# A change to a kernel

A Trainium2 kernel in Tile. Each change is traced through the code before it is run; then its result is given, and at the end why.

## The inputs

From the reference program:

~~~python
D_MODEL = 1024
BATCH = 1
SEQ = 1024
DEPTH = 1
DEC_BATCH = 1
DEC_SEQ = 2048
PAST_LEN = 128
GRID_W = 64
N_MEM = 256
HEAD_DIM = 64
N_HEADS = 8
N_KV_HEADS = 2
ATTN_W = N_HEADS * HEAD_DIM
KV_W = N_KV_HEADS * HEAD_DIM
POOL_W = 256
POOL_WINDOWS = (2, 4, 8, 16)
POOL_GROUP = POOL_W // len(POOL_WINDOWS)
N_XHEADS = 4
XATTN_W = N_XHEADS * HEAD_DIM
MIX_W = POOL_W + ATTN_W + XATTN_W
IN_W = 2 * POOL_W + 2 * ATTN_W + 2 * KV_W + 2 * XATTN_W
Q_BLOCK = 128
ROPE_THETA = 10000.0
ROPE_PAIRS = HEAD_DIM // 4
EPS = 1e-6
kernel_name = "hybrid_pool_gqa_memory_encoder"
SPLITS = [int(i) for i in np.cumsum([POOL_W, POOL_W, ATTN_W, KV_W, KV_W, ATTN_W, XATTN_W])]
_drawn_inputs = setup_inputs
def setup_inputs(seed: int = 0) -> dict:
    key = jax.random.key(seed)
    ks = jax.random.split(key, 16)
    f32 = jnp.float32
    def gain(k, shape):
        return 1.0 + 0.02 * jax.random.normal(k, shape, f32)
    return {
        "x_prompt": jax.random.normal(ks[0], (BATCH, SEQ, D_MODEL), f32),
        "x_sample": jax.random.normal(ks[1], (DEC_BATCH, DEC_SEQ, D_MODEL), f32),
        "mem_prompt": jax.random.normal(ks[2], (BATCH, N_MEM, D_MODEL), f32),
        "mem_sample": jax.random.normal(ks[3], (DEC_BATCH, N_MEM, D_MODEL), f32),
        "norm_pre": gain(ks[4], (DEPTH, D_MODEL)),
        "norm_post": gain(ks[5], (DEPTH, D_MODEL)),
        "w_in": jax.random.normal(ks[6], (DEPTH, D_MODEL, IN_W), f32) * D_MODEL ** -0.5,
        "pool_w": jax.random.normal(ks[7], (DEPTH, len(POOL_WINDOWS), POOL_GROUP, POOL_GROUP), f32) * POOL_GROUP ** -0.5,
        "pool_scale": 1.0 + 0.1 * jax.random.normal(ks[8], (DEPTH, POOL_W), f32),
        "q_norm": gain(ks[9], (DEPTH, HEAD_DIM)),
        "k_norm": gain(ks[10], (DEPTH, HEAD_DIM)),
        "mem_norm": gain(ks[11], (DEPTH, D_MODEL)),
        "w_mem_kv": jax.random.normal(ks[12], (DEPTH, D_MODEL, 2 * XATTN_W), f32) * D_MODEL ** -0.5,
        "w_out": jax.random.normal(ks[13], (DEPTH, MIX_W, D_MODEL), f32) * MIX_W ** -0.5,
    }
def setup_inputs(seed=0):
    import zlib
    import numpy as np
    out = dict(_drawn_inputs(seed))
    spreads = {}
    factors = {'norm_pre': 2.757, 'norm_post': 3.824, 'q_norm': 8.0, 'k_norm': 8.0, 'mem_norm': 8.0}
    for name, (base, spread) in spreads.items():
        noise = np.random.default_rng([zlib.crc32(name.encode()), seed]).standard_normal(out[name].shape)
        drawn = base * np.exp(spread * noise) if base else spread * noise
        out[name] = __import__('jax').numpy.asarray(drawn.astype(out[name].dtype))
    for name, factor in factors.items():
        out[name] = (out[name] * factor).astype(out[name].dtype)
    return out
~~~

## The kernel

This version passes the check below. Parts that the changes do not touch are left out, as marked.

~~~python
from contextlib import ExitStack
import concourse.bass as bass
import concourse.tile as tile
from concourse import mybir
from concourse.masks import make_identity
F32 = mybir.dt.float32
F32R = mybir.dt.float32r
AF = mybir.ActivationFunctionType
ALU = mybir.AluOpType
AX = mybir.AxisListType
PSUM = bass.MemoryType.PSUM
DRAM = bass.MemoryType.DRAM
D = 1024
NC = D // 128
EPS = 1e-6
NMEM = 256
SEQS = (("prompt", 1024), ("sample", 2048))
WINDOWS = (2, 4, 8, 16)
def encoder(ctx, tc, I, O):
    nc = tc.nc
    dram = ctx.enter_context(tc.tile_pool(name="scratch", bufs=1, space=DRAM))
    def scratch(name, shape):
        return dram.tile(shape, F32, name=name, tag=name)
    blocks = [(s, b) for s, (_, T) in enumerate(SEQS) for b in range(T // 512)]
    DQ = {}
    DQX = {}
    DG = {}
# ... lines 28 to 32 left out
        for kind in range(4):
            DG[s, b, kind] = scratch(f"dg{s}_{b}_{kind}", [128, 4, 2, 128])
    DP = [scratch(f"dp{s}", [128, 2, T]) for s, (_, T) in enumerate(SEQS)]
    DK = [scratch(f"dk{s}", [2, 3, 64, T]) for s, (_, T) in enumerate(SEQS)]
    DV = [scratch(f"dv{s}", [2, 128, T // 128, 64]) for s, (_, T) in enumerate(SEQS)]
    DKM = scratch("dkm", [2, 2, 64, 2, 2, NMEM])
    DVM = [scratch(f"dvm{s}", [128, 2, 4, 64]) for s in range(2)]
    const = ctx.enter_context(tc.tile_pool(name="const", bufs=1))
    ident = const.tile([128, 128], F32, name="ident")
    make_identity(nc, ident)
    mhalf = const.tile([128, 8], F32, name="mhalf")
    nc.vector.memset(mhalf, -0.5)
    def rsqrt(pool, ss, n, count, tag):
        r = pool.tile([128, n], F32, name="rs", tag=tag)
        nc.vector.tensor_scalar(out=r, in0=ss, scalar1=1.0 / count, scalar2=EPS,
                                op0=ALU.mult, op1=ALU.add)
        nc.gpsimd.tensor_tensor(out=r, in0=r, in1=mhalf[:, 0:n], op=ALU.pow)
        return r
    def split(hi, lo, src):
        nc.scalar.copy(out=hi, in_=src)
        nc.vector.tensor_tensor(out=lo, in0=src, in1=hi.bitcast(F32), op=ALU.subtract)
    KH, DH, DL, V = [], [], [], []
    K2, lanes32, rows64 = [], [], []
    def open_early():
        for kind in range(2):
            KH.append(early.tile([128, 2048], F32R, name=f"KH{kind}"))
        DH.append(early.tile([128, 2048], F32R, name="DH0"))
        DL.append(early.tile([128, 2048], F32R, name="DL0"))
        K2.append(early.tile([128, 2, 2, NMEM], F32R, name="K2"))
        lanes32.extend(early.tile([128, 32], F32, name=f"top{n}") for n in range(2))
        rows64.extend(early.tile([128, 512], F32R, name=f"rows{n}") for n in range(2))
        for t in lanes32:
            nc.vector.memset(t, 0.0)
        for t in rows64:
            nc.vector.memset(t.bitcast(F32), 0.0)
    has_K, has_V = set(), set()
    def load_K(s, kind, tiles, which):
        if (s, kind, which) in has_K:
            return
        has_K.add((s, kind, which))
        if kind == 2:
            nc.sync.dma_start(out=K2[0].bitcast(F32), in_=DKM[s].rearrange("j d c x m -> (j d) c x m"))
            return
        for h in range(2):
            for a in range(0, SEQS[s][1], 1024):
                nc.sync.dma_start(out=tiles[kind][64 * h:64 * h + 64, a:a + 1024].bitcast(F32),
                                  in_=DK[s][kind][which, :, a:a + 1024])
    def load_V(s, kind):
        has_V.add((s, kind))
        if kind == 2:
            nc.sync.dma_start(out=V[2], in_=DVM[s])
            return
        for a in range(0, SEQS[s][1] // 128, 8):
            nc.sync.dma_start(out=V[kind][:, a:a + 8], in_=DV[s][kind][:, a:a + 8])
    raws = {}
    def load_w_out(c):
        raws[c] = dbl.tile([128, D], F32, name="raw", tag=("y", "xr")[c % 2], bufs=1)
        nc.sync.dma_start(out=raws[c], in_=I["w_out"][0, 128 * c:128 * c + 128])
    def split_w_out(c):
        raw = raws.pop(c)
        nc.scalar.copy(out=wo_hi[:, c], in_=raw)
        nc.gpsimd.tensor_tensor(out=wo_lo[:, c], in0=raw, in1=wo_hi[:, c].bitcast(F32), op=ALU.subtract)
    def load_npost():
        nc.sync.dma_start(out=npost, in_=I["norm_post"].broadcast_to([128, D]))
    def lanes_to_rows(t, name):
        r = early.tile([128, 32], F32, name="rows32", tag=f"r{name}", bufs=2)
        nc.vector.transpose(out=r, in_=t)
        return r
    BASE = (2, 4, 6)
    class Group:
        def __init__(self, n, s, p, kind):
            self.n, self.s, self.p, self.kind = n, s, p, kind
            T = SEQS[s][1]
            self.chunks = 2 if kind == 2 else T // 128
            self.parts = 1 if kind == 2 else T // 512
            self.pieces = [(0, j) for j in range(2)] if kind == 2 else \
                [(a, lane) for a in range(self.parts) for lane in range(4)]
            self.P, self.S = {}, {}
        def load(self):
            s, p, kind = self.s, self.p, self.kind
            load_K(s, kind, KH, 0)
            self.q = early.tile([128, 2, 512], F32R, name="q", tag="q", bufs=4)
            src = DQX[s, p // 2][p % 2].rearrange("j d x c q -> (j d) x (c q)") if kind == 2 else \
                DQ[s, p, kind].rearrange("j d x t i q -> (j d) x (t i q)")
            nc.sync.dma_start(out=self.q.bitcast(F32), in_=src)
            self.top = lanes32[self.n % 2]
            self.rows = rows64[self.n % 2]
            if self.parts > 1:
                self.nb = early.tile([128, self.parts, 8], F32, name="nb", tag="nb", bufs=2)
        def load_late(self):
            s, p, kind = self.s, self.p, self.kind
            if (s, kind) not in has_V:
                load_V(s, kind)
            self.gate = dbl.tile([128, 2, 2, 128], F32, name="gate", tag="gate", bufs=4)
            g = DG[s, p // 2, 1 + kind][:, 2 * p % 4:2 * p % 4 + 2]
            if kind < 2:
                nc.sync.dma_start(out=self.gate, in_=g)
                return
            for i in range(2):
                nc.sync.dma_start(out=self.gate[:, i], in_=g[:, :, i])
        def largest(self, n):
            a, lane = self.pieces[n]
            S = psn.tile([128, 1024], F32, name="N", tag="N")
            if self.kind == 2:
                for x in range(2):
                    for j in range(2):
                        h = slice(64 * j, 64 * j + 64)
                        nc.tensor.matmul(S[:, 512 * j + 256 * x:512 * j + 256 * x + 256],
                                         lhsT=self.q[h, 0, 256 * lane + 128 * x:256 * lane + 128 * x + 128],
                                         rhs=K2[0][h, lane, 0], start=True, stop=True)
                S = S.rearrange("p (j x k) -> p j x k", j=2, x=2)
                out = self.top[:, 0:8].rearrange("p (j i x) -> p j i x", j=2, i=2)[:, :, lane]
            else:
                for j in range(2):
                    h = slice(64 * j, 64 * j + 64)
                    nc.tensor.matmul(S[:, 512 * j:512 * j + 512],
                                     lhsT=self.q[h, 0, 128 * lane:128 * lane + 128],
                                     rhs=KH[self.kind][h, 512 * a:512 * a + 512], start=True, stop=True)
                S = S.rearrange("p (j k) -> p j k", j=2)
                out = self.nb[:, a].rearrange("p (j i) -> p j i", j=2)[:, :, lane]
            nc.vector.tensor_reduce(out=out, in_=S, axis=AX.X, op=ALU.max, negate=True)
            if n == len(self.pieces) - 1:
                self.shift()
        def shift(self):
            if self.parts > 1:
                nc.vector.tensor_reduce(out=self.top[:, 0:8], in_=self.nb.rearrange("p a i -> p i a"),
                                        axis=AX.X, op=ALU.min)
                load_K(self.s, self.kind, DH, 1)
                load_K(self.s, self.kind, DL, 2)
            r = lanes_to_rows(self.top, "top")
            for j in range(2):
                row = self.rows[64 * j:64 * j + 1].rearrange("o (i b r) -> o i b r", b=4, r=32)
                for b in range(4):
                    nc.sync.dma_start(out=row[:, :, b].bitcast(F32), in_=r[32 * b + 4 * j:32 * b + 4 * j + 4])
        def weights(self, k):
            self.P[k] = dbl.tile([128, 2, 512], F32, name="P", tag="P", bufs=PBUFS)
            halves = [(slice(64 * j, 64 * j + 64), 512 * j) for j in range(2)]
            keys = slice(128 * k, 128 * k + 128)
            if k < 2:
                self.S[k] = pss.tile([128, 1024], F32, name="S", tag="S")
                for h, at in halves:
                    nc.tensor.matmul(self.S[k][:, at:at + 512], lhsT=ones_r[h], rhs=self.rows[h],
                                     start=True, stop=False, skip_group_check=True)
            S = self.S[k % 2]
            for n, (kx, qx) in enumerate(((0, 0), (0, 1), (1, 0))):
                for i in range(2 if self.kind == 2 else 1):
                    x, w = (256 * i, 256) if self.kind == 2 else (0, 512)
                    for h, at in halves:
                        K = K2[0][h, i, kx, keys] if self.kind == 2 else (DH, DL)[kx][self.kind][h, keys]
                        nc.tensor.matmul(S[:, at + x:at + x + w], lhsT=K, rhs=self.q[h, qx, x:x + w],
                                         start=False, stop=n == 2, skip_group_check=True)
            nc.scalar.activation(out=self.P[k].rearrange("p j q -> p (j q)"), in_=S, func=AF.Exp)
        def sums(self, k):
            if k == 0:
                return
            if k == 1:
                self.z = dbl.tile([128, 2, 512], F32, name="z", tag="z")
            flat = "p j q -> p (j q)"
            z, P = self.z.rearrange(flat), self.P[k].rearrange(flat)
            a = self.P[0].rearrange(flat) if k == 1 else z
            cut = CUT[self.s]
            if cut:
                nc.gpsimd.tensor_tensor(out=z[:, :cut], in0=a[:, :cut], in1=P[:, :cut], op=ALU.add)
            nc.vector.tensor_tensor(out=z[:, cut:], in0=a[:, cut:], in1=P[:, cut:], op=ALU.add)
        def values(self, ks):
            if ks[0] == 0:
                self.acc = psa.tile([128, 512], F32, name="acc", tag="acc")
            for k in ks:
                P = self.P.pop(k)
                for i in range(2 if self.kind == 2 else 1):
                    x = slice(256 * i, 256 * i + 256) if self.kind == 2 else slice(0, 512)
                    for j in range(2):
                        v = V[2][:, k, 2 * i + j] if self.kind == 2 else V[self.kind][:, k]
                        nc.tensor.matmul(self.acc[64 * j:64 * j + 64, x], lhsT=v, rhs=P[:, j, x],
                                         start=(k, i) == (0, 0), stop=k == self.chunks - 1,
                                         skip_group_check=True)
        def totals(self):
            self.zt = psa.tile([128, 512], F32, name="acc", tag="acc")
            for q in range(4):
                nc.tensor.matmul(self.zt[32 * q:32 * q + 32, 0:256], lhsT=ones,
                                 rhs=self.z[:, q // 2, 256 * (q % 2):256 * (q % 2) + 256],
                                 start=True, stop=True)
        def take(self):
            self.o = self.gate.rearrange("p i t q -> p (i t q)")
            nc.vector.tensor_tensor(out=self.o, in0=self.acc, in1=self.o, op=ALU.mult)
        def inverse(self):
            r = dbl.tile([128, 8, 32], F32, name="rz", tag="rz", bufs=1)
            nc.vector.transpose(out=r.rearrange("p b r -> p (b r)"), in_=self.zt[:, 0:256])
            one = dbl.tile([128, 8], F32, name="ro", tag="ro", bufs=1)
            nc.vector.reciprocal(out=one, in_=r[:, :, 0])
            nc.vector.tensor_copy(out=r, in_=one.unsqueeze(2).broadcast_to([128, 8, 32]))
            self.gz = dbl.tile([128, 512], F32, name="gz", tag="gz")
            back = self.gz[:, 0:256]
            nc.vector.transpose(out=back, in_=r.rearrange("p b r -> p (b r)"))
            rows = dram.tile([4, 256], F32, name="rows", tag="rows", bufs=4)
            nc.sync.dma_start(out=rows, in_=back[0:128:32])
            for j in range(2):
                src = rows[2 * j:2 * j + 2].rearrange("l q -> (l q)").unsqueeze(0)
                nc.sync.dma_start(out=self.gz[64 * j:64 * j + 64], in_=src.broadcast_to([64, 512]))
        def mix_out(self, slot, pair):
            store_mix(slot, pair, BASE[self.kind], self.o, self.gz,
                      "p (t c q) -> p c t q" if self.kind < 2 else "p (c t q) -> p c t q")
    def store_mix(slot, pair, c, a, b, v="p (c t q) -> p c t q"):
        a, b = a.rearrange(v, c=2, t=2), b.rearrange(v, c=2, t=2)
        e = nc.vector if pair.last else nc.gpsimd
        e.tensor_tensor(out=a, in0=a, in1=b, op=ALU.mult)
        def high():
            nc.scalar.copy(out=pair.parts()[0][:, c:c + 2], in_=a)
        def low():
            hi, lo = [m[:, c:c + 2] for m in pair.parts()]
            e.tensor_tensor(out=lo, in0=a, in1=hi.bitcast(F32), op=ALU.subtract)
        free = max(slot, pair.free)
        at(free + 0.4, high)
        at(free + 0.6, low)
    class Pair:
        def __init__(self, s, p):
            self.s, self.p = s, p
            self.last = (s, p) == (0, SEQS[0][1] // 256 - 1)
            self.mix = None
        def load_pool(self):
            s, p = self.s, self.p
            t = 2 * p % 4
            self.g = own.tile([128, 2, 2, 128], F32, name="pg", tag="pg")
            self.u = own.tile([128, 2, 256], F32, name="pu", tag="pu")
            for c in range(2):
                nc.sync.dma_start(out=self.g[:, c], in_=DG[s, p // 2, 0][:, t:t + 2, c])
            nc.sync.dma_start(out=self.u, in_=DP[s][:, :, 256 * p:256 * p + 256])
        def parts(self):
            if self.mix is None:
                self.mix = [own.tile([128, NC, 2, 128], F32R, name="mix", tag=f"mix{hl}") for hl in range(2)]
            return self.mix
        def pool(self, slot):
            store_mix(slot, self, 0, self.u.rearrange("p c q -> p (c q)"),
                      self.g.rearrange("p c t q -> p (c t q)"))
        def todo(self):
            tiles = [Output(self, x) for x in range(2)]
            order = (0, 1, 2, 3, 6, 7, 4, 5)
            if self.last:
                return [(o, h, c, c == order[0], c == order[-1]) for cs in (order[:6], order[6:])
                        for o in tiles for h in range(2) for c in cs]
            out = []
            for o in tiles:
                for h in range(2):
                    out += [(o, h, c, c == order[0], c == order[-1]) for c in order]
            return out
    class Output:
        def __init__(self, pair, x):
            self.pair, self.x, self.last = pair, x, pair.last
            self.s, self.t = pair.s, 2 * pair.p + x
            self.both = None
        def start(self):
            s, t = self.s, self.t
            tag = dict(tag="P", bufs=PBUFS) if self.last else dict(tag="xr", bufs=1)
            self.xr = dbl.tile([128, D], F32, name="xr", **tag)
            nc.sync.dma_start(out=self.xr, in_=I[("x_prompt", "x_sample")[s]][0, 128 * t:128 * t + 128])
            tag = dict(tag="P", bufs=PBUFS) if self.last else dict(tag="y", bufs=1)
            self.y = dbl.tile([128, D], F32, name="y", **tag)
            self.ss = dbl.tile([128, 2], F32, name="ssy", tag="ssy")
        def piece(self, h, c, first, final):
            if self.last:
                if self.both is None:
                    self.start()
                    self.both = pss.tile([128, 1024], F32, name="S", tag="S")
                ps = self.both[:, 512 * h:512 * h + 512]
            else:
                if first:
                    self.ps = pso.tile([128, 512], F32, name="py", tag="py")
                ps = self.ps
            mh, ml = [m[:, c, self.x] for m in self.pair.mix]
            cols = slice(512 * h, 512 * h + 512)
            nc.tensor.matmul(ps, lhsT=mh, rhs=wo_hi[:, c, cols], start=first, stop=False)
            nc.tensor.matmul(ps, lhsT=mh, rhs=wo_lo[:, c, cols], start=False, stop=False)
            nc.tensor.matmul(ps, lhsT=ml, rhs=wo_hi[:, c, cols], start=False, stop=final)
        def half_out(self, h):
            if not self.last:
                if h == 0:
                    self.start()
                nc.scalar.copy(out=self.y[:, 512 * h:512 * h + 512], in_=self.ps)
        def square(self, h):
            junk = own.tile([128, 512], mybir.dt.bfloat16, name="junk2", tag="junk2")
            src = self.both if self.last else self.y
            nc.scalar.activation(out=junk, in_=src[:, 512 * h:512 * h + 512], func=AF.Square,
                                 accum_out=self.ss[:, h:h + 1])
        def norm(self):
            s1 = dbl.tile([128, 1], F32, name="s1", tag="s1")
            nc.vector.tensor_tensor(out=s1, in0=self.ss[:, 0:1], in1=self.ss[:, 1:2], op=ALU.add)
            self.r = rsqrt(dbl, s1, 1, D, "rsy")
        def out(self):
            s, t, x, y = self.s, self.t, self.xr, self.y
            n = 2 if self.last else 1
            for h in range(n):
                c = slice(D // n * h, D // n * h + D // n)
                nc.vector.scalar_tensor_tensor(out=y[:, c], in0=(self.both if self.last else y)[:, c],
                                               scalar=self.r[:, 0:1], in1=npost[:, c],
                                               op0=ALU.mult, op1=ALU.mult)
                (nc.vector if h else nc.gpsimd).tensor_tensor(out=x[:, c], in0=x[:, c], in1=y[:, c], op=ALU.add)
                nc.sync.dma_start(out=O[("y_prompt", "y_sample")[s]][0, 128 * t:128 * t + 128, c],
                                  in_=x[:, c])
    CUT = (0, 512)
    HOLD = (12, 21)
    LEAD, PBUFS = 1, 5
    pairs = [Pair(s, p) for s in (1, 0) for p in range(SEQS[s][1] // 256)]
    groups = []
    for pair in pairs:
        kinds = (2, 0, 1) if pair is pairs[0] else (0, 2, 1)
        pair.groups = [Group(len(groups) + n, pair.s, pair.p, kind) for n, kind in enumerate(kinds)]
        groups += pair.groups
    turns = [(g, k) for g in groups for k in range(0, g.chunks, 2)]
    later = {}
    def at(turn, f, *args):
        later.setdefault(round(turn, 2), []).append((f, args))
    def due(turn):
        for f, args in later.pop(round(turn, 2), ()):
            f(*args)
    first = {}
    for n, (g, k) in enumerate(turns):
        first.setdefault(g, n)
    fill, until = [], [0]
    def open_fill(pair, turn):
        fill.extend(pair.todo())
        n = pairs.index(pair) + 1
        until[0] = first[pairs[n].groups[0]] + HOLD[pairs[n].s] if n < len(pairs) else turn
    for pair in pairs:
        ends = [first[g] + g.chunks // 2 - 1 for g in pair.groups]
        at(min(ends), pair.load_pool)
        pair.free = 6 if pair is pairs[0] else first[pair.groups[0]] + HOLD[pair.s]
        at(min(ends) + 2, pair.pool, min(ends) + 2)
        for g in pair.groups:
            wait = first[g] + g.chunks // 2 + 2
            at(wait + 0.6, g.mix_out, wait + 1, pair)
        at(max(max(ends) + 5, pair.free + 1), open_fill, pair, max(max(ends) + 5, pair.free + 1))
    value_runs, sums_at = {}, {}
    for g in groups:
        n, c = first[g], g.chunks // 2
        at(n + 0.2, g.load_late)
        for k in range(c):
            value_runs[n + k + 1] = g, [2 * k, 2 * k + 1]
        at(n + c + 0.6, g.take)
        sums_at[n + c + 1] = g
    for c in range(NC):
        at(2 + c, load_w_out, c)
        at(3 + c + 0.6, split_w_out, c)
    at(4 + NC, load_npost)
    looks, n = {}, len(turns)
    left = {g: list(range(len(g.pieces))) for g in groups}
    while any(left.values()):
        n -= 1
        for _ in range(2):
            able = [g for g in groups if left[g] and first[g] - LEAD > n]
            if able:
                looks.setdefault(n, []).insert(0, (able[0], left[able[0]].pop()))
    ahead = [x for n in sorted(looks) if n < 0 for x in looks[n]]
    loads = {}
    for n in looks:
        for g, k in looks[n]:
            if k == 0:
                loads.setdefault(max(n - 2, -1), []).append(g)
    def look(turn):
        if looks.get(turn):
            g, n = looks[turn].pop(0)
            g.largest(n)
    order = {mybir.EngineType.PE, mybir.EngineType.Activation, mybir.EngineType.DVE,
             mybir.EngineType.Pool}
    def look_ahead():
        if ahead:
            g, n = ahead.pop(0)
            g.largest(n)
    with ExitStack() as p1:
        one = p1.enter_context(tc.tile_pool(name="p1one", bufs=1))
        two = p1.enter_context(tc.tile_pool(name="p1two", bufs=2))
        big = p1.enter_context(tc.tile_pool(name="p1big", bufs=2))
        front = ExitStack()
        fone = front.enter_context(tc.tile_pool(name="p1fone", bufs=1, side="right"))
        ftwo = front.enter_context(tc.tile_pool(name="p1ftwo", bufs=2, side="right"))
        heads, heads2 = ExitStack(), ExitStack()
        pst = heads.enter_context(tc.tile_pool(name="pst", bufs=2, space=PSUM, side="right"))
        psz = p1.enter_context(tc.tile_pool(name="psz", bufs=4, space=PSUM))
        SB = [("mem", 0, 1, 0)] + [("tok", s, 2, 2 * i) for s, (_, T) in enumerate(SEQS)
                                   for i in range(T // 1024)]
        def rows(sb, blk, i):
            kind, s, _, b0 = SB[sb]
            if kind == "mem":
                return I[("mem_prompt", "mem_sample")[i // 2]][0, 128 * (i % 2):128 * (i % 2) + 128]
            t = 512 * (b0 + blk) + 128 * i
            return I[("x_prompt", "x_sample")[s]][0, t:t + 128]
        gains = {}
        def hT_block(sb, blk):
            kind = SB[sb][0]
            hi = big.tile([128, NC, 512], F32R, name="hT_hi", tag="hT_hi")
            lo = big.tile([128, NC, 512], F32R, name="hT_lo", tag="hT_lo")
            for i in range(4):
                x = ftwo.tile([128, D], F32, name="x", tag="x", bufs=4)
                nc.sync.dma_start(out=x, in_=rows(sb, blk, i))
                if kind not in gains:
                    gains[kind] = fone.tile([128, D], F32, name="gain", tag="gain")
                    src = I["mem_norm" if kind == "mem" else "norm_pre"]
                    nc.sync.dma_start(out=gains[kind], in_=src.broadcast_to([128, D]))
                junk = fone.tile([128, D], mybir.dt.bfloat16, name="junk", tag="junk")
                ss = ftwo.tile([128, 1], F32, name="ss", tag="ss")
                nc.scalar.activation(out=junk, in_=x, func=AF.Square, accum_out=ss)
                r = rsqrt(ftwo, ss, 1, D, "rsx")
                nc.vector.scalar_tensor_tensor(out=x, in0=x, scalar=r[:, 0:1], in1=gains[kind],
                                               op0=ALU.mult, op1=ALU.mult)
                for half in range(2):
                    pt = pst.tile([128, 4, 128], F32, name="pt", tag="pt")
                    for c in range(4):
                        cc = 4 * half + c
                        nc.tensor.transpose(out=pt[:, c], in_=x[:, 128 * cc:128 * cc + 128],
                                            identity=ident)
                    cs = slice(4 * half, 4 * half + 4)
                    split(hi[:, cs, 128 * i:128 * i + 128], lo[:, cs, 128 * i:128 * i + 128], pt)
            return hi, lo
        def weights(src, pieces, cuts=1):
            n = sum(w for _, w in pieces)
            raw = big.tile([128, NC, 384], F32, name="wraw", tag="wraw", bufs=1)
            hi = big.tile([128, NC, 384], F32R, name="w_hi", tag="w_hi")
            lo = big.tile([128, NC, 384], F32R, name="w_lo", tag="w_lo")
            for q in range(cuts):
                cs, at = slice(NC // cuts * q, NC // cuts * (q + 1)), 0
                for start, w in pieces:
                    cols = src[:, start:start + w].rearrange("(c p) f -> p c f", p=128)
                    nc.sync.dma_start(out=raw[:, cs, at:at + w], in_=cols[:, cs])
                    at += w
                split(hi[:, cs, 0:n], lo[:, cs, 0:n], raw[:, cs, 0:n])
            return hi, lo
        def product(ps, terms, beside=lambda: None):
            n = len(terms)
            for c, (sh, sl, mh, ml) in enumerate(terms):
                nc.tensor.matmul(ps, lhsT=sh, rhs=mh, start=c == 0, stop=False)
                nc.tensor.matmul(ps, lhsT=sh, rhs=ml, start=False, stop=False)
                nc.tensor.matmul(ps, lhsT=sl, rhs=mh, start=False, stop=c == n - 1)
                if c % 2:
                    beside()
        def natural(hT, w, i, col, width):
            ps = psz.tile([128, 512], F32, name="pz", tag="pz")
            tk = slice(128 * i, 128 * i + 128)
            product(ps[:, 0:width], [(hT[0][:, c, tk], hT[1][:, c, tk],
                                      w[0][:, c, col:col + width], w[1][:, c, col:col + width])
                                     for c in range(NC)])
            return ps[:, 0:width]
        def transposed(hT, w, col, *beside):
            ps = psz.tile([128, 512], F32, name="pz", tag="pz")
            f = slice(col, col + 128)
            product(ps, [(w[0][:, c, f], w[1][:, c, f], hT[0][:, c], hT[1][:, c]) for c in range(NC)], *beside)
            return ps
        NTT = SEQS[1][1] // 128
        def rope_tables():
            out = []
            raw = [ftwo.tile([128, NTT, 64], F32, name="ropec", tag="ropec", bufs=1),
                   ftwo.tile([128, NTT, 64], F32, name="ropes", tag="ropes", bufs=1)]
            for r, key in zip(raw, ("rope_c", "rope_s")):
                nc.sync.dma_start(out=r, in_=I[key])
            for key in ("k_norm", "q_norm"):
                g = fone.tile([128, 2, 64], F32, name="hg", tag="hg" + key)
# ... lines 487 to 495 left out
                for j in range(2):
                    if key == "q_norm":
                        t = raw[j]
                    else:
                        t = fone.tile([128, NTT, 64], F32, name="ropek", tag=f"ropek{j}")
# ... lines 501 to 506 left out
        def norm_rope(ps, parts, tt):
            n = sum(h for h, _ in parts)
            w = 64 * n
            z = ftwo.tile([128, 384], F32, name="z", tag="z")
            sq = ftwo.tile([128, 384], F32, name="sq", tag="sq")
            t1 = ftwo.tile([128, 384], F32, name="t1", tag="t1")
            nc.scalar.copy(out=z[:, 0:w], in_=ps[:, 0:w])
            nc.scalar.activation(out=sq[:, 0:w], in_=ps[:, 0:w], func=AF.Square)
            ss = ftwo.tile([128, 6], F32, name="ssh", tag="ssh")
# ... lines 516 to 540 left out
        steps = [fone.tile([128, 128], F32, name=f"kprev{n}") for n in range(2)]
        def heads_transposed(src, npair, keys=None):
            pt = pst.tile([128, 4, 128], F32, name="ptq", tag="ptq")
            for c in range(npair):
                nc.tensor.transpose(out=pt[:, c], in_=src[:, 128 * c:128 * c + 128], identity=ident)
            o = ftwo.tile([128, 2, 3, 128], F32R, name="qst", tag="qst")
            split(o[:, 0, 0:npair], o[:, 1, 0:npair], pt[:, 0:npair])
            if keys is not None:
                old = steps[keys % 2]
                d = pt[:, 1]
                if keys > 1:
                    d = ftwo.tile([128, 128], F32, name="kstep", tag="kstep")
# ... lines 553 to 556 left out
        def store_heads(o, c, dst, j):
            nc.sync.dma_start(out=dst, in_=o[64 * j:64 * j + 64, :, c].bitcast(F32))
        def group_n0(s, b, hT, w):
            for i in range(4):
                tt = 4 * b + i
                ps = natural(hT, w, i, 0, 384)
                o = heads_transposed(norm_rope(ps, [(6, rope["q"])], tt), 3)
                for j in range(2):
                    nc.sync.dma_start(
                        out=DQ[s, tt // 2, 0][j, :, :, tt % 2],
                        in_=o[64 * j:64 * j + 64, :, 0:2].bitcast(F32))
                    store_heads(o, 2, DQ[s, tt // 2, 1][j, :, :, tt % 2, 0], j)
        def group_n1(s, b, hT, w):
            if not rope:
                rope.update(zip("qk", rope_tables()))
            for i in range(4):
                tt = 4 * b + i
                ps = natural(hT, w, i, 0, 384)
                vst = ftwo.tile([128, 2, 64], F32, name="vst", tag="vst")
# ... lines 576 to 583 left out
        poolw = one.tile([128, 2, 128], F32, name="poolw")
        pscale = one.tile([128, 2], F32, name="pscale")
        invw = one.tile([128, 2], F32, name="invw")
        edge = one.tile([128, 2, 16], F32, name="edge")
        def pool_constants():
            nc.vector.memset(poolw, 0.0)
            nc.sync.dma_start(out=edge, in_=I["pool_edge"])
            for g in range(4):
                p = slice(64 * (g % 2), 64 * (g % 2) + 64)
                nc.sync.dma_start(out=poolw[p, g // 2, 64 * (g % 2):64 * (g % 2) + 64],
                                  in_=I["pool_w"][0, g])
                nc.vector.memset(invw[p, g // 2:g // 2 + 1], 1.0 / WINDOWS[g])
            nc.sync.dma_start(out=pscale, in_=I["pool_scale"][0].rearrange("(c p) -> p c", p=128))
        pool_state = {}
        def pool_chunk(s, b, c, ps):
            if not pool_state:
                pool_constants()
            T = SEQS[s][1]
            first, last = b == 0, 512 * (b + 1) == T
            L = 512 + 32
            u = two.tile([128, L], F32, name="u", tag=f"u{c}")
# ... lines 605 to 613 left out
            s2 = one.tile([128, L], F32, name="s2", tag="s2")
            s4 = one.tile([128, L], F32, name="s4", tag="s4")
            sm = one.tile([128, L], F32, name="sm", tag="sm")
            def add(out, a, sh, lo, hi, rows_):
                nc.gpsimd.tensor_tensor(out=out[rows_, lo:hi], in0=a[rows_, lo - sh[0]:hi - sh[0]],
                                        in1=a[rows_, lo + sh[1]:hi + sh[1]], op=ALU.add)
# ... lines 620 to 641 left out
            while at < hi:
                n = min(512, hi - at)
                pm = pst.tile([128, 512], F32, name="pm", tag="ptq")
# ... lines 645 to 651 left out
        def gate_chunk(s, b, kind, c, ps):
            g = big.tile([128, 512], F32, name="gst", tag="gst")
            nc.scalar.activation(out=g, in_=ps, func=AF.Silu)
            nc.sync.dma_start(out=DG[s, b, kind][:, :, c],
                              in_=g.rearrange("p (i t) -> p i t", t=128))
        def qx_chunk(s, b, c, ps):
            o = big.tile([128, 2, 512], F32R, name="qxst", tag="qxst", bufs=1)
            split(o[:, 0], o[:, 1], ps)
            for j in range(2):
                for hl in range(2):
                    nc.sync.dma_start(
                        out=DQX[s, b][:, j, :, hl, c].rearrange("p d q -> d p q"),
                        in_=o[64 * j:64 * j + 64, hl].rearrange("d (p q) -> d p q", p=2).bitcast(F32))
        CH = [(0, pool_chunk, (0,)), (128, pool_chunk, (1,)),
# ... lines 666 to 669 left out
        def chunks_group(chunks):
            def run(s, b, hT, w, *beside):
                for k, (_, f, args) in enumerate(chunks):
                    f(s, b, *args, transposed(hT, w, 128 * k, *beside))
            pieces = []
            for col, _, _ in chunks:
                if pieces and pieces[-1][0] + pieces[-1][1] == col:
                    pieces[-1] = (pieces[-1][0], pieces[-1][1] + 128)
                else:
                    pieces.append((col, 128))
            return pieces, run
        w_in = I["w_in"][0]
        w_mem = I["w_mem_kv"][0]
# ... lines 683 to 685 left out
        def mem_k(s, b, hT, w):
            for c in range(2):
                ps = transposed(hT, w, 128 * c)
                o = big.tile([128, 2, 512], F32R, name="qxst", tag="qxst", bufs=1)
                nc.vector.tensor_scalar(out=ps, in0=ps, scalar1=0.125, scalar2=None, op0=ALU.mult)
                split(o[:, 0], o[:, 1], ps)
                for j in range(2):
                    for hl in range(2):
                        nc.sync.dma_start(
                            out=DKM[:, j, :, c, hl].rearrange("s d m -> d s m"),
                            in_=o[64 * j:64 * j + 64, hl].rearrange("d (s m) -> d s m", s=2).bitcast(F32))
        def mem_v(s, b, hT, w):
            for i in range(4):
                ps = natural(hT, w, i, 0, 256).rearrange("p (h d) -> p h d", d=64)
                vst = ftwo.tile([128, 4, 64], F32, name="vmst", tag="vmst", bufs=1)
                nc.scalar.copy(out=vst, in_=ps)
                nc.sync.dma_start(out=DVM[i // 2][:, i % 2], in_=vst)
        mem_groups = [(w_mem, [(256, 256)], mem_v), (w_mem, [(0, 256)], mem_k)]
        def groups_of(sb):
            return mem_groups if SB[sb][0] == "mem" else tok_groups
        def first_weights(sb):
            src, pieces, _ = groups_of(sb)[0]
            return weights(src, pieces, cuts=2 if sb == 0 else 1)
        cur = [hT_block(0, 0)]
        nxt_w = first_weights(0)
        rope = {}
        early = psn = None
        for sb, (kind, s, nb, b0) in enumerate(SB):
            groups = groups_of(sb)
            nxt = []
            for gi, (src, pieces, run) in enumerate(groups):
                w = nxt_w
                if gi + 1 < len(groups):
                    nxt_w = weights(groups[gi + 1][0], groups[gi + 1][1])
                elif sb + 1 < len(SB):
                    nxt_w = first_weights(sb + 1)
                final = gi + 1 == len(groups)
                last = sb + 1 == len(SB)
                if last and gi == 3:
                    front.close()
                    early = ctx.enter_context(tc.tile_pool(name="early", bufs=1, side="right", reuse_waits="tile"))
                    open_early()
                    for g in loads.pop(-1):
                        g.load()
                if last and gi == 3:
                    heads.close()
                    psn = heads2.enter_context(tc.tile_pool(name="psn", bufs=2, space=PSUM, side="right", reuse_waits="tile"))
                for blk in range(nb):
                    if kind == "mem" and gi == 0 and blk == 0:
                        nxt.append(hT_block(sb + 1, 0))
                    if last and final:
                        with tc.manual_schedule(engines={mybir.EngineType.PE}):
                            run(s, b0 + blk, cur[blk], w, look_ahead)
                    else:
                        run(s, b0 + blk, cur[blk], w)
                    if final and sb + 1 < len(SB) and len(nxt) < SB[sb + 1][2]:
                        nxt.append(hT_block(sb + 1, len(nxt)))
            cur = nxt
    heads2.close()
    def pool(name, bufs, space=bass.MemoryType.SB):
        return ctx.enter_context(tc.tile_pool(name=name, bufs=bufs, space=space, reuse_waits="tile"))
    own = pool("p2one", 1)
    dbl = pool("p2two", 2)
    psn = pool("psn2", 1, PSUM)
    pss = pool("pss", 2, PSUM)
    psa = pool("psa", 1, PSUM)
    pso = pool("pso", 1, PSUM)
    ones = own.tile([128, 32], F32, name="ones")
    nc.vector.memset(ones, 1.0)
    ones_r = own.tile([128, 128], F32R, name="ones_r")
    nc.vector.memset(ones_r.bitcast(F32), 1.0)
    DH.append(own.tile([128, 2048], F32R, name="DH1"))
    DL.append(own.tile([128, 2048], F32R, name="DL1"))
    V += [own.tile([128, 16, 64], F32, name=f"V{kind}") for kind in range(2)]
    V.append(own.tile([128, 2, 4, 64], F32, name="V2"))
    wo_hi = own.tile([128, NC, D], F32R, name="wo_hi")
    wo_lo = own.tile([128, NC, D], F32R, name="wo_lo")
    npost = own.tile([128, D], F32, name="npost")
    def project(turn):
        n = -(-len(fill) // max(1, until[0] - turn)) if fill else 0
        for _ in range(n):
            out, h, c, start, final = fill.pop(0)
            out.piece(h, c, start, final)
            if final:
                if h == 0 and not out.last:
                    for m in sorted(later):
                        for x in [x for x in later[m] if x[0].__name__ in ("square", "norm", "out")]:
                            later[m].remove(x)
                            x[0](*x[1])
                out.half_out(h)
                at(turn + 0.6, out.square, h)
                if h == 1:
                    at(turn + 1, out.norm)
                    at(turn + 1.6, out.out)
                yield
        yield
    with tc.manual_schedule(engines=order):
        turn = 0
        while turn < len(turns) or later or fill:
            g, k = turns[turn] if turn < len(turns) else (None, 0)
            before, kb = turns[turn - 1] if 0 < turn <= len(turns) else (None, 0)
            for x in loads.get(turn, ()):
                x.load()
            due(turn)
            look(turn)
            if before:
                before.sums(kb + 1)
            due(turn + 0.2)
            if g:
                g.weights(k)
                g.weights(k + 1)
            look(turn)
            if turn in sums_at:
                sums_at[turn].totals()
                sums_at[turn].inverse()
            if g:
                g.sums(k)
            due(turn + 0.4)
            pieces = project(turn)
            if turn in sums_at or (fill and until[0] > turn):
                next(pieces)
            if turn in value_runs:
                h, ks = value_runs[turn]
                h.values(ks)
            for _ in pieces:
                pass
            due(turn + 0.6)
            turn += 1
_INS = ("x_prompt", "x_sample", "mem_prompt", "mem_sample", "norm_pre", "norm_post", "w_in", "pool_w",
        "pool_scale", "q_norm", "k_norm", "mem_norm", "w_mem_kv", "w_out")
def _shape_constants():
    import numpy as np
    T = SEQS[1][1]
    freqs = np.power(np.float32(10000.0), -np.arange(16, dtype=np.float32) / np.float32(16))
    t = np.arange(T)
    row = (t // 64).astype(np.float32)[:, None] * freqs
    col = (t % 64).astype(np.float32)[:, None] * freqs
    c = np.concatenate([np.cos(row), np.cos(row), np.cos(col), np.cos(col)], axis=1)
    s = np.concatenate([-np.sin(row), np.sin(row), -np.sin(col), np.sin(col)], axis=1)
    edge = np.ones((128, 2, 16), np.float32)
    for g, w in enumerate(WINDOWS):
        p = slice(64 * (g % 2), 64 * (g % 2) + 64)
        for i in range(8):
            edge[p, g // 2, i] = w / (i + w - w // 2 - max(0, i - w // 2))
            e = i - 8
            edge[p, g // 2, 8 + i] = w / (min(0, e + w - w // 2) - (e - w // 2))
    c, s = [np.ascontiguousarray(x.astype(np.float32).reshape(T // 128, 128, 64).transpose(1, 0, 2))
            for x in (c, s)]
    return {"rope_c": c, "rope_s": s, "pool_edge": edge}
def kernel(**inputs):
    import numpy as np
# ... lines 837 to 841 left out
    I = {n: nc.dram_tensor(n, a.shape, mybir.dt.from_np(a.dtype), kind="ExternalInput").ap()
         for n, a in arrays.items()}
    O = {"y_" + n: nc.dram_tensor("y_" + n, (1, T, D), F32, kind="ExternalOutput").ap() for n, T in SEQS}
    with tile.TileContext(nc, schedule_with_timeline_sim=True) as tc, ExitStack() as ctx:
        encoder(ctx, tc, I, O)
    r = run_bass_kernel_spmd(nc, [arrays], core_ids=[0])
    return tuple(r.results[0]["y_" + n] for n, _ in SEQS)
~~~

## The check

Each version is built for the chip and then run in the instruction-level simulator with its race detector on. The run must end, and the outputs must be finite and agree with the reference within bounds. A version can fail by a data race, a semaphore race, a deadlock, NaN or inf, wrong values, a read of memory that it has not written, or a refusal by the build. The simulator fills memory that was never written with NaN and refuses most reads of bytes that still belong to an earlier tile. Tile gives a tile its slot at its first write; tiles of one tag take their slots in the order in which the code first writes them, while other ready work may be reordered; a deadlock over slots is found when the kernel is built. The race detector takes semaphore waits and drains, with what follows from them, as order. Queue order serves between TensorE's matmuls and transposes, except in the row-tile case below; on another engine it does not order a compute instruction's write after an earlier compute instruction's read, whatever the distance. It also counts as data races, when nothing orders them, two engines on one PSUM bank and 32-partition quadrant, reads included; two matmuls from different row tiles of one tiling mode into one bank and quadrant; and two Pool instructions in which different Q7 cores both read or both write the same 16 partitions, the cores being counted from each operand's start partition. A wait on an engine's compute instruction covers its earlier compute instructions. Most reads of SBUF or PSUM bytes last written under another tensor's name are refused, padding included.

## Change 1, to the kernel above

~~~diff
--- before.py
+++ after.py
@@ -198,7 +198,7 @@
             if ks[0] == 0:
                 self.acc = psa.tile([128, 512], F32, name="acc", tag="acc")
             for k in ks:
-                P = self.P.pop(k)
+                P = self.P[k]
                 for i in range(2 if self.kind == 2 else 1):
                     x = slice(256 * i, 256 * i + 256) if self.kind == 2 else slice(0, 512)
                     for j in range(2):
@@ -207,7 +207,8 @@
                                          start=(k, i) == (0, 0), stop=k == self.chunks - 1,
                                          skip_group_check=True)
         def totals(self):
-            self.zt = psa.tile([128, 512], F32, name="acc", tag="acc")
+            self.zt = pso.tile([128, 512], F32, name="py", tag="py") if self.kind == 2 else \
+                psa.tile([128, 512], F32, name="acc", tag="acc")
             for q in range(4):
                 nc.tensor.matmul(self.zt[32 * q:32 * q + 32, 0:256], lhsT=ones,
                                  rhs=self.z[:, q // 2, 256 * (q % 2):256 * (q % 2) + 256],
@@ -215,9 +216,11 @@
         def take(self):
             self.o = self.gate.rearrange("p i t q -> p (i t q)")
             nc.vector.tensor_tensor(out=self.o, in0=self.acc, in1=self.o, op=ALU.mult)
+        def turned(self):
+            self.r = dbl.tile([128, 8, 32], F32, name="rz", tag="rz", bufs=1)
+            nc.vector.transpose(out=self.r.rearrange("p b r -> p (b r)"), in_=self.zt[:, 0:256])
         def inverse(self):
-            r = dbl.tile([128, 8, 32], F32, name="rz", tag="rz", bufs=1)
-            nc.vector.transpose(out=r.rearrange("p b r -> p (b r)"), in_=self.zt[:, 0:256])
+            r = self.r
             one = dbl.tile([128, 8], F32, name="ro", tag="ro", bufs=1)
             nc.vector.reciprocal(out=one, in_=r[:, :, 0])
             nc.vector.tensor_copy(out=r, in_=one.unsqueeze(2).broadcast_to([128, 8, 32]))
@@ -242,8 +245,8 @@
             hi, lo = [m[:, c:c + 2] for m in pair.parts()]
             e.tensor_tensor(out=lo, in0=a, in1=hi.bitcast(F32), op=ALU.subtract)
         free = max(slot, pair.free)
-        at(free + 0.4, high)
-        at(free + 0.6, low)
+        at(free + 0.6, high)
+        at(free + 1, low)
     class Pair:
         def __init__(self, s, p):
             self.s, self.p = s, p
@@ -258,7 +261,9 @@
                 nc.sync.dma_start(out=self.g[:, c], in_=DG[s, p // 2, 0][:, t:t + 2, c])
             nc.sync.dma_start(out=self.u, in_=DP[s][:, :, 256 * p:256 * p + 256])
         def parts(self):
-            if self.mix is None:
+            if self.mix is None and self.last:
+                self.mix = [K[0].rearrange("p (c x q) -> p c x q", c=NC, x=2) for K in (DH, DL)]
+            elif self.mix is None:
                 self.mix = [own.tile([128, NC, 2, 128], F32R, name="mix", tag=f"mix{hl}") for hl in range(2)]
             return self.mix
         def pool(self, slot):
@@ -317,19 +322,18 @@
             s1 = dbl.tile([128, 1], F32, name="s1", tag="s1")
             nc.vector.tensor_tensor(out=s1, in0=self.ss[:, 0:1], in1=self.ss[:, 1:2], op=ALU.add)
             self.r = rsqrt(dbl, s1, 1, D, "rsy")
-        def out(self):
+        def out(self, h):
             s, t, x, y = self.s, self.t, self.xr, self.y
-            n = 2 if self.last else 1
-            for h in range(n):
-                c = slice(D // n * h, D // n * h + D // n)
-                nc.vector.scalar_tensor_tensor(out=y[:, c], in0=(self.both if self.last else y)[:, c],
-                                               scalar=self.r[:, 0:1], in1=npost[:, c],
-                                               op0=ALU.mult, op1=ALU.mult)
-                (nc.vector if h else nc.gpsimd).tensor_tensor(out=x[:, c], in0=x[:, c], in1=y[:, c], op=ALU.add)
-                nc.sync.dma_start(out=O[("y_prompt", "y_sample")[s]][0, 128 * t:128 * t + 128, c],
-                                  in_=x[:, c])
+            c = slice(512 * h, 512 * h + 512)
+            nc.vector.scalar_tensor_tensor(out=y[:, c], in0=(self.both if self.last else y)[:, c],
+                                           scalar=self.r[:, 0:1], in1=npost[:, c],
+                                           op0=ALU.mult, op1=ALU.mult)
+            e = nc.vector if h and self.last else nc.gpsimd
+            e.tensor_tensor(out=x[:, c], in0=x[:, c], in1=y[:, c], op=ALU.add)
+            nc.sync.dma_start(out=O[("y_prompt", "y_sample")[s]][0, 128 * t:128 * t + 128, c],
+                              in_=x[:, c])
     CUT = (0, 512)
-    HOLD = (12, 21)
+    HOLD, PIECES = (13, 21), (8, 4)
     LEAD, PBUFS = 1, 5
     pairs = [Pair(s, p) for s in (1, 0) for p in range(SEQS[s][1] // 256)]
     groups = []
@@ -347,32 +351,33 @@
     first = {}
     for n, (g, k) in enumerate(turns):
         first.setdefault(g, n)
-    fill, until = [], [0]
-    def open_fill(pair, turn):
+    fill = []
+    def open_fill(pair):
         fill.extend(pair.todo())
-        n = pairs.index(pair) + 1
-        until[0] = first[pairs[n].groups[0]] + HOLD[pairs[n].s] if n < len(pairs) else turn
     for pair in pairs:
         ends = [first[g] + g.chunks // 2 - 1 for g in pair.groups]
         at(min(ends), pair.load_pool)
-        pair.free = 6 if pair is pairs[0] else first[pair.groups[0]] + HOLD[pair.s]
+        pair.free = first[pair.groups[0]] + (6 if pair is pairs[0] or pair.last else HOLD[pair.s])
         at(min(ends) + 2, pair.pool, min(ends) + 2)
         for g in pair.groups:
             wait = first[g] + g.chunks // 2 + 2
             at(wait + 0.6, g.mix_out, wait + 1, pair)
-        at(max(max(ends) + 5, pair.free + 1), open_fill, pair, max(max(ends) + 5, pair.free + 1))
+        at(max(max(ends) + 5, pair.free + 2), open_fill, pair)
     value_runs, sums_at = {}, {}
     for g in groups:
         n, c = first[g], g.chunks // 2
         at(n + 0.2, g.load_late)
-        for k in range(c):
-            value_runs[n + k + 1] = g, [2 * k, 2 * k + 1]
-        at(n + c + 0.6, g.take)
-        sums_at[n + c + 1] = g
+        for k in range(0, c, 2):
+            value_runs[n + k + 1] = g, list(range(2 * k, min(2 * k + 4, 2 * c)))
+        end = max(n + c, n + 2)
+        at(end + 0.1, g.take)
+        sums_at[n + c] = g
+        at(n + c + 1.1, g.turned)
+        at(n + c + 1.4, g.inverse)
     for c in range(NC):
-        at(2 + c, load_w_out, c)
-        at(3 + c + 0.6, split_w_out, c)
-    at(4 + NC, load_npost)
+        at(2 + 2 * c, load_w_out, c)
+        at(3 + 2 * c + 0.4, split_w_out, c)
+    at(4 + 2 * NC, load_npost)
     looks, n = {}, len(turns)
     left = {g: list(range(len(g.pieces))) for g in groups}
     while any(left.values()):
@@ -386,7 +391,7 @@
     for n in looks:
         for g, k in looks[n]:
             if k == 0:
-                loads.setdefault(max(n - 2, -1), []).append(g)
+                loads.setdefault(max(n - 3, -1), []).append(g)
     def look(turn):
         if looks.get(turn):
             g, n = looks[turn].pop(0)
@@ -762,8 +767,9 @@
     wo_lo = own.tile([128, NC, D], F32R, name="wo_lo")
     npost = own.tile([128, D], F32, name="npost")
     def project(turn):
-        n = -(-len(fill) // max(1, until[0] - turn)) if fill else 0
-        for _ in range(n):
+        if turn in value_runs or not fill:
+            return
+        for _ in range(PIECES[turns[turn][0].s] if turn < len(turns) else 8):
             out, h, c, start, final = fill.pop(0)
             out.piece(h, c, start, final)
             if final:
@@ -775,10 +781,10 @@
                 out.half_out(h)
                 at(turn + 0.6, out.square, h)
                 if h == 1:
-                    at(turn + 1, out.norm)
-                    at(turn + 1.6, out.out)
-                yield
-        yield
+                    at(turn + 1.2, out.norm)
+                    at(turn + 1.4, out.out, 0)
+                    at(turn + 2.4, out.out, 1)
+                break
     with tc.manual_schedule(engines=order):
         turn = 0
         while turn < len(turns) or later or fill:
@@ -788,6 +794,7 @@
                 x.load()
             due(turn)
             look(turn)
+            due(turn + 0.1)
             if before:
                 before.sums(kb + 1)
             due(turn + 0.2)
@@ -795,20 +802,15 @@
                 g.weights(k)
                 g.weights(k + 1)
             look(turn)
-            if turn in sums_at:
-                sums_at[turn].totals()
-                sums_at[turn].inverse()
             if g:
                 g.sums(k)
             due(turn + 0.4)
-            pieces = project(turn)
-            if turn in sums_at or (fill and until[0] > turn):
-                next(pieces)
+            project(turn)
             if turn in value_runs:
                 h, ks = value_runs[turn]
                 h.values(ks)
-            for _ in pieces:
-                pass
+            if turn in sums_at:
+                sums_at[turn].totals()
             due(turn + 0.6)
             turn += 1
 _INS = ("x_prompt", "x_sample", "mem_prompt", "mem_sample", "norm_pre", "norm_post", "w_in", "pool_w",
~~~

### Trace

**Step 1. The hunks in order.**
- `values`: `self.P.pop(k)` becomes `self.P[k]`.
- `totals`: kind 2 places `zt` in `pso`, tag "py", one buffer; other kinds stay on `psa`, tag "acc".
- `turned` is split from `inverse`; it writes tag "rz".
- `store_mix`: `high` moves to +0.6, `low` to +1.
- `parts`: the last pair's mix becomes views of `DH[0]` and `DL[0]`.
- `out(h)` handles 512 columns a call.
- `HOLD` is (13, 21), and `PIECES` is (8, 4).
- `open_fill` loses `until`; `pair.free` and the opening turn change.
- `value_runs` covers four chunks every second turn; `take`, totals, `turned`, `inverse` and the w_out loads move.
- Loads come three turns ahead.
- `project` is a plain function that skips value turns, takes `PIECES` items and breaks after a final one.
- The loop gains `due(turn + 0.1)`; totals follow the values.

**Step 2. Does the dropped `pop` pin slots?** The only other reader is `sums`, through `self.P[k]` and `self.P[0]`. A slot's release depends on the tile's accessors, not on a dictionary entry. Five P buffers are used. At n+1, P0..P3 are live and values reads them. At n+2, `before.sums(3)` precedes `weights(4)`; P4 takes the fifth slot and P5 takes P0's, whose readers are already issued. At n+3, P6 and P7 take the slots of P1 and P2. No later instruction is needed. This closes.

**Step 3. Value turns and sums.** With c=8 the runs are n+1, n+3, n+5, n+7, each with four chunks; the last is [12..15], and those weights are issued in n+6 and n+7. With c=4 they are n+1 and n+3. With c=1 there is n+1 with [0, 1]. The last sum comes from `before.sums(kb + 1)` in turn n+c, ahead of `totals()` in the same turn. No keys collide: a kind 2 group at m uses m+1, and its successor starts at m+2. This closes.

**Step 4. The "acc" bank, one buffer.** For c=8, acc is finished at n+7, read by `take` at n+8.1, then zt is written late in n+8 and read by `turned` at n+9.1. The next group's acc is first written late in n+9. For kind 2 at m, acc is written at m+1 and taken at m+2.1; the next acc is written late in m+2. Each reader precedes the next writer in program order, so "acc" closes.

**Step 5. Do all `later` keys get popped?** New offsets are .1 (take, turned), .4 (inverse, split_w_out, out), 1.2 (norm, key .2) and integer keys. The loop calls due for .0, .1, .2, .4 and .6. `square` is added at turn+0.6 from `project`, before that due. Nothing is left stranded.

**Step 6. Last pair's mix in DH[0].** The rearrangement gives 8·2·128 = 2048, the tile's width, F32R as before. With F its first turn, kind 0 reads DH[0] in F..F+3; the first `high` comes at F+6.6. Kind 2 reads K2 and kind 1 reads DH[1]. All eight chunks c are written at bases 0, 2, 4 and 6 under the same tile. This closes.

**Step 7. Does `fill.pop(0)` run dry?** A non-last half has 8 items and ends in a break; batches of 4 or 8 never pass a final item. The last pair has 24 items in three batches of 8, then 2 items per break. It ends on a final item. This closes.

**Step 8. Who shares "py" now?** `piece` allocates `self.ps = pso.tile(... tag="py")` on `first`, and the bank is free only after `half_out` copies it, which follows the eighth piece. `totals` for kind 2 also allocates "py". `pso = pool("pso", 1, PSUM)` gives a single slot. Question: can a half be open when a kind 2 total is issued?

Pair one has kinds (2, 0, 1): first = 0, 1, 9; ends = 0, 8, 16. Its free is 6, so `max(max(ends) + 5, pair.free + 2)` = max(21, 8) = 21. Pair two starts at 17: kind 0 at 17..24, kind 2 at 25, kind 1 at 26..33. The value turns are 18, 20, 22, 24, 26, 27, 29, 31, 33. The first `project` turns from 21 on are 21, 23, 25, 28, 30. `PIECES[turns[turn][0].s]` with s=1 is 4.

- Turn 21: fill is opened by `due(21)`; output 0, h=0, items 1-4, "py" allocated.
- Turn 23: items 5-8, final, `half_out(0)`, break.
- Turn 25: h=1, items 1-4; `first` allocates "py" again.
- Turn 26: `turn in value_runs`, so `project` returns. `sums_at[25 + 1]` is the kind 2 group, and `totals` writes zt in "py".
- Turn 27: a value turn, no pieces.
- Turn 28: h=1 items 5-8, final, then `half_out(1)`.

**Step 9. Consequence.** The matmul on zt at turn 26 needs the only "py" slot. That slot belongs to h=1's ps, whose remaining accessors include TensorE matmuls issued in turn 28 and the ScalarE copy after them. The loop runs in `tc.manual_schedule(engines=order)`, and `order` contains PE, so TensorE keeps the written order. The zt matmul stands before turn 28's matmuls, yet it can start only after them. The cycle lies on one engine and no timing avoids it.

**Step 10. Do later pairs avoid it?** Pair two: free = 17+21 = 38, opening max(38, 40) = 40. Pair three starts at 34, kind 2 at 42, totals at 43. Turns 40 and 42 complete h=0, and h=1 begins at 45. That phase fits; only the first pair opens two turns earlier relative to its successor (F+4 against F+6) and straddles. The old code put no total in "py", so that pool had no such conflict.

**Step 11. Remaining places.** `out` with h=1 runs at +2.4 and the early flush still runs these by name in key order, so the single xr and y buffers are released in order. w_out raws: load c at 2+2c, split at 3+2c+0.4, finished by 17.4, before the first output's `start` at 23. npost is loaded at 20, before its first use. `turned` at m+2.1 and `inverse` at m+2.4 follow zt. The separate `turned` and `inverse` keep "rz" in order, with group turns at least one apart.

**Step 12. Weighing.** One fault was found: the slot cycle on "py" at turns 25-28, certain on every schedule and met at build, before any simulated value exists. The other changed accesses close. The forecast is a deadlock over slots reported when the kernel is built.

Verdict before the run: it deadlocks (chance of passing: 4 in 100).

### Result

The version deadlocked.

~~~text
DeadlockException: Deadlock detected!
Tile pu_8129 (needed by I-8132, InstDMACopy from kernel.py::262) is waiting for a slot of tag 'pu' (without tag= or offset=, a tile's tag is its name) of pool 'p2one' (bufs=1); all of that tag's slots are held by pu_7307.
Tile xr_7758 (needed by I-7759, InstDMACopy from kernel.py::292) is waiting for a slot of tag 'xr' (without tag= or offset=, a tile's tag is its name) of pool 'p2two' (bufs=1); all of that tag's slots are held by xr_7299.
Tile gate_8187 (needed by I-8188, InstDMACopy from kernel.py::132) is waiting for a slot of tag 'gate' (without tag= or offset=, a tile's tag is its name) of pool 'p2two' (bufs=4); all of that tag's slots are held by gate_7011, gate_7365, gate_7434, gate_7808.
Tile q_8030 (needed by I-8031, InstDMACopy from kernel.py::117) is waiting for a slot of tag 'q' (without tag= or offset=, a tile's tag is its name) of pool 'early' (bufs=4); all of that tag's slots are held by q_6853, q_7206, q_7624, q_7947.
Tile pg_8969 (needed by I-8971, InstDMACopy from kernel.py::261) is waiting for a slot of tag 'pg' (without tag= or offset=, a tile's tag is its name) of pool 'p2one' (bufs=1); all of that tag's slots are held by pg_8128.
Tile py_7480 (needed by I-7481, InstMatmult from kernel.py::213) is waiting for a slot of tag 'py' (without tag= or offset=, a tile's tag is its name) of pool 'pso' (bufs=1); all of that tag's slots are held by py_7406.
If the tiles on a line above must be live at the same time, raise bufs= for their tag or give some of them another tag.
  line 847, in kernel: with tile.TileContext(nc, schedule_with_timeline_sim=True) as tc, ExitStack() as ctx:
~~~

## Trying a fix

Steps 8 and 9 found it: py_7480 is the kind 2 `zt` of line 213, and py_7406 the half straddling turn 26. `low` at `free + 1` hides another cycle: turn 141 issues pair eight's `pool` before pair seven's `low`, which holds the only "pu".

~~~diff
--- before.py
+++ after.py
@@ -359,9 +359,9 @@
         at(min(ends), pair.load_pool)
         pair.free = first[pair.groups[0]] + (6 if pair is pairs[0] or pair.last else HOLD[pair.s])
-        at(min(ends) + 2, pair.pool, min(ends) + 2)
+        at(min(ends) + 2.1, pair.pool, min(ends) + 2)
         for g in pair.groups:
             wait = first[g] + g.chunks // 2 + 2
             at(wait + 0.6, g.mix_out, wait + 1, pair)
-        at(max(max(ends) + 5, pair.free + 2), open_fill, pair)
+        at(max(max(ends) + (7 if pair is pairs[0] else 5), pair.free + 2), open_fill, pair)
     value_runs, sums_at = {}, {}
     for g in groups:
~~~

Opening at 23 puts the first pair's halves in turns 23 and 25, 28 and 30, 32 and 34, 36 and 38, clear of the total at 26; the next mix write comes at 38.6. At 141, 150, 159 and 168 `low` now precedes the next `pool`, run at key .1. Gate, P and acc slots recount cleanly. No tile is added; a pass is likely, an unseen race the main risk. Chance of passing: 80 in 100.

The patched version passed the check.

The pass confirms that both edits together cure the fault; it does not prove the `pool` hunk alone, and the patched version was not run on a chip. In the trace's counting, "pair eight's `pool`" and "pair seven's `low`" are pair nine's and pair eight's. What is given up is the first pair's opening at 21, now 23, and the key of each `pool`, now 0.1 later.

## Why change 1 failed

A written order on an engine closes a slot cycle when a tile's first write, or an instruction that waits for that write, stands before an access, on the same engine, that the slot's holder still owes, and no other slot of the tag can come free. The rule comes from the check's text on slots and from `manual_schedule`, whose `order` holds PE and Pool. Before the change `zt` stayed under "acc", so the pieces had "py" to themselves, and `low` at `free + 0.6` came ahead of the next pair's `pool`.

On a chip. The build stops while the instructions are being ordered, so no program exists and nothing reaches a chip.

The trace in hindsight. The forecast was right, for the real cause: steps 8 and 9 decided it, and the message bears them out.

Step 12 is false where it says that the other changed accesses close. With `low` at `free + 1`, the last sample pair (first turn 119, free 140) has its `low` at 141, and the first prompt pair (first turn 136) has its `pool` at `min(ends) + 2` = 141 as well. `pair.pool` was put under that key at setup, so its Pool instruction on the new "pu" tile is written before the `low` that still reads the old one. That instruction waits for the DMA that fills the new tile, and the DMA waits for the one buffer of "pu". By the code that is a second slot cycle, which no step examined and which no run showed separately.

In the patched version `pool` comes at 141.1, after that `low`. Its pass also shows that the rest of the change, the `DH[0]` and `DL[0]` mix views and the shared "py" tag included, passes the check with these two keys moved.

To carry over. When a second kind of tile joins a single-buffer PSUM tag inside a manually ordered PE stream, and the first kind's accumulation is split over several turns, list the turns at which each accumulation opens and is evacuated for every pair, the first included. Check that no first write of the other kind falls between an opening and its last matmul. When a last reader moves to a later key, check what now runs ahead of it, under that key or an earlier one.
